# A change to a kernel

A Trainium2 kernel in raw Bass. Each change is traced through the code before it is run; then its result is given, and at the end why.

## The inputs

From the reference program:

~~~python
D_MODEL = 1024
BATCH = 1
SEQ = 512
DEPTH = 4
CHUNK = 64
N_META = 16
N_MIXERS = 4
EPS = 1e-6
NEG_INF = -1e30
ROPE_BASE = 10000.0
Q_BLOCK = 128
MLA_HEADS = 8
MLA_NOPE = 128
MLA_ROPE = 64
MLA_V = 128
MLA_QK = MLA_NOPE + MLA_ROPE
MLA_Q_LORA = 384
MLA_KV_LORA = 256
HGRN_EXPAND = 128
HGRN_HEADS = D_MODEL // HGRN_EXPAND
HGRN_DK = HGRN_EXPAND
HGRN_DV = D_MODEL // HGRN_HEADS
HGRN_CHUNK = 16
S5_GROUP = 16
S5_GROUPS = D_MODEL // S5_GROUP
S5_STATE = 64
S5_DT_MIN = 1e-3
S5_DT_MAX = 1e-1
RET_HEADS = 4
RET_DK = D_MODEL // RET_HEADS
RET_DV = 2 * RET_DK
FFN_HIDDEN = 2816
CONV_WIDTH = 3
N_MLA_L = (DEPTH + 3) // 4
N_HGRN_L = (DEPTH + 2) // 4
N_S5_L = (DEPTH + 1) // 4
N_RET_L = DEPTH // 4
kernel_name = "chunk_causal_hybrid_trunk"
F32 = jnp.float32
~~~

The reference program's inputs, by name, type and shape:

~~~text
x: float32 [1, 512, 1024]
meta_tokens: float32 [16, 1024]
norm_mix_g: float32 [4, 1024]
norm_ffn_g: float32 [4, 1024]
mla_w_down: float32 [1, 1024, 704]
mla_cq_norm_g: float32 [1, 384]
mla_ckv_norm_g: float32 [1, 256]
mla_w_uq: float32 [1, 384, 1536]
mla_w_ukv: float32 [1, 256, 2048]
mla_q_head_g: float32 [1, 192]
mla_k_head_g: float32 [1, 192]
mla_w_o: float32 [1, 1024, 1024]
hgrn_w_in: float32 [1, 1024, 4096]
hgrn_lb_logits: float32 [4, 1024]
hgrn_o_norm_g: float32 [1, 128]
hgrn_w_o: float32 [1, 1024, 1024]
s5_lam_re: float32 [1, 64, 64]
s5_lam_im: float32 [1, 64, 64]
s5_log_dt: float32 [1, 64]
s5_b_re: float32 [1, 64, 64, 16]
s5_b_im: float32 [1, 64, 64, 16]
s5_c_re: float32 [1, 64, 16, 64]
s5_c_im: float32 [1, 64, 16, 64]
s5_d: float32 [1, 1024]
s5_w_glu: float32 [1, 1024, 2048]
ret_w_in: float32 [1, 1024, 6144]
ret_gn_g: float32 [1, 2048]
ret_w_o: float32 [1, 2048, 1024]
ffn_w_up: float32 [4, 1024, 5632]
ffn_conv_w: float32 [4, 3, 5632]
ffn_conv_b: float32 [4, 5632]
ffn_w_down: float32 [4, 2816, 1024]
~~~

## The kernel

This version passes the check below. Parts that the changes do not touch are left out, as marked.

~~~python
from contextlib import ExitStack
import concourse.bass as bass
from concourse import mybir
F32 = mybir.dt.float32
F32R = mybir.dt.float32r
ALU = mybir.AluOpType
ACT = mybir.ActivationFunctionType
AX = mybir.AxisListType
P = 128
D = 1024
DT = D // P
SEQ, META = 512, 16
T = SEQ + META
# ... lines 14 to 20 left out
QB = SEQ // P
# ... lines 22 to 33 left out
RH, RDK, RDV = 4, 256, 512
# ... lines 35 to 43 left out
class Order:
    def __init__(self, sem, names, start=0):
        self.sem, self.names, self.start = sem, list(names), start
        self.index = {n: k for k, n in enumerate(self.names)}
        assert len(self.index) == len(self.names)
        self.at = 0
    def one(self, name):
        assert self.names[self.at] == name, (self.names[self.at], name)
        self.at = (self.at + 1) % len(self.names)
        return 1
    def step(self, name):
        self.one(name)
        return self.sem
    def done(self, name, round_=0):
        return round_ * len(self.names) + (self.start + self.index[name] + 1)
# ... lines 59 to 68 left out
def trunk(nc, a, stages):
# ... lines 70 to 74 left out
    with ctx:
        def sem(name):
            return ctx.enter_context(nc.semaphore(name))
# ... lines 78 to 99 left out
        ub = sb("ub", [P, 2, T + 2])
# ... lines 101 to 106 left out
        NW = (KT - 8) * 2
        work = sb("work", [P, NW, T], at=work_at)
# ... lines 109 to 116 left out
        tile_free = sem("tile_free")
# ... lines 118 to 136 left out
        def flat(g):
            return ps[:, g % 4].rearrange("p a b -> p (a b)")
# ... lines 139 to 145 left out
        def round_unit(act, u0, i=0, per=0):
# ... lines 147 to 152 left out
            act.activation(wr[:, s, 0].rearrange("p a b -> p (a b)"), raw[:, s, :], ACT.Copy).then_inc(hi_ready, 1)
        def split_unit(pool, u0, i=0, per=0):
# ... lines 155 to 158 left out
            pool.tensor_tensor(wr[:, s, 1].rearrange("p a b -> p (a b)"), raw[:, s, :],
                               wr[:, s, 0].rearrange("p a b -> p (a b)").bitcast(F32), ALU.subtract).then_inc(lo_ready, 1)
# ... lines 161 to 197 left out
            def one(name, ins, wait=True):
                ins.then_inc(o.sem, o.one((pre, name)))
                if wait:
                    dve.wait_ge(o.sem, o.done((pre, name), r))
# ... lines 202 to 234 left out
                        before={k: (tail_low.sem, tail_low.done("lo", 8 * n + k)) for k in range(DT) if t == 0})
# ... lines 236 to 261 left out
                act.sem_inc(tail_hi.sem, tail_hi.one("hi"))
                return
            act.activation(xs[:, m + 4 * i, 0], h[:, m + 4 * i], ACT.Copy, scale=gain_of(n, m, i))\
               .then_inc(tail_hi.sem, tail_hi.one("hi"))
# ... lines 266 to 270 left out
        def tail_low_(eng, n, m, i=0):
            eng.wait_ge(tail_hi.sem, tail_hi.done("hi", 8 * n + m + 4 * i))
            if n in unsplit:
                eng.sem_inc(tail_low.sem, tail_low.one("lo"))
                return
            eng.scalar_tensor_tensor(xs[:, m + 4 * i, 1], h[:, m + 4 * i], gain_of(n, m, i), xs[:, m + 4 * i, 0].bitcast(F32),
                                     ALU.mult, ALU.subtract).then_inc(tail_low.sem, tail_low.one("lo"))
        def last_stage_over(eng, n):
            eng.wait_ge(tail_sum.sem, tail_sum.done("summed", 8 * n + 7))
            eng.wait_ge(tail_low.sem, tail_low.done("lo", 8 * n + 7))
# ... lines 281 to 319 left out
            pe.wait_ge(up_low.sem, up_low.done(("lo", 1), end - 1))
            late = {KT - 2 + j: (up_low.sem, up_low.done(("lo", j), end)) for j in range(2)}
# ... lines 322 to 334 left out
        def ffn_dve(dve, n, layer, u0, g0, last):
# ... lines 336 to 341 left out
            def low(j, i, back):
                dve.wait_ge(up_act.sem, up_act.done(("hi", j), R + i - back))
                lo = hid[:, bass.ds(i * 2 + j - 2 * back, 1), 1].rearrange("p a b -> p (a b)")
                hi = hid[:, bass.ds(i * 2 + j - 2 * back, 1), 0].rearrange("p a b -> p (a b)")
                dve.tensor_tensor(lo, scr[:, 3], hi.bitcast(F32), ALU.subtract).then_inc(up_low.sem, up_low.one(("lo", j)))
# ... lines 347 to 382 left out
            dve.wait_ge(up_low.sem, up_low.done(("lo", 1), R + KT // 2 - 1))
            def down(m, i):
                dve.wait_ge(unit_done, ug + 3 * m + 3 + i * 12)
                if last:
                    hm = h[:, m + 4 * i, META:T]
                    dve.tensor_tensor(hm, flat(gg + m)[:, 0:SEQ], hm, ALU.add).then_inc(tile_free, 1)
# ... lines 389 to 411 left out
                           .then_inc(up_act.sem, up_act.one(("hi", j)))
# ... lines 413 to 446 left out
        def mla(n, u0, g0):
# ... lines 448 to 450 left out
            flat_work = work[:].rearrange("p a b -> p (a b)")
# ... lines 452 to 529 left out
            v_pe, v_act = sem("mla_v_pe"), sem("mla_v_act")
# ... lines 531 to 544 left out
            m_act = Order(sem("mla_m_act"), ["exp", "copy", "hi"])
            m_dve = Order(sem("mla_m_dve"), ["max", "less", "total", "inverse", "prob", "lo"])
# ... lines 547 to 550 left out
            def over(s, h):
                return {"V": lambda: (v_act, h + 1), "kn": lambda: (p_act.sem, p_act.done("kn", h)),
# ... lines 553 to 560 left out
                        "O3": lambda: (a_dve3.sem, a_dve3.done("lo3", h)), "TM": lambda: (m_act.sem, m_act.done("copy")),
                        "OM": lambda: (m_dve.sem, m_dve.done("lo"))}[s]()
            def pe_(pe):
# ... lines 564 to 574 left out
                def values(b):
# ... lines 576 to 578 left out
                    else:
                        pe.wait_ge(v_act, 1)
# ... lines 581 to 584 left out
                            pe.wait_ge(l_dve.sem, l_dve.done(("lo", 3 + k)))
# ... lines 586 to 592 left out
                    mm.then_inc(v_pe if b < QB else unit_done, 1)
                cq, ckv = [split[t] for t in range(3)], [split[t] for t in (3, 4)]
                lows = {k: (l_dve.sem, l_dve.done(("lo", k))) for k in range(3)}
# ... lines 596 to 658 left out
                def meta_turned(h):
                    free("TM", h)
                    pe.wait_ge(m_dve.sem, m_dve.done("prob"))
# ... lines 662 to 665 left out
                def meta_output(h):
                    free("OM", h)
                    pe.wait_ge(m_act.sem, m_act.done("copy"))
# ... lines 669 to 706 left out
                def last_cycle(h):
# ... lines 708 to 721 left out
                    pe.wait_ge(m_dve.sem, m_dve.done("lo"))
# ... lines 723 to 772 left out
            def dve_(dve):
# ... lines 774 to 794 left out
                        dve.wait_ge(l_act.sem, l_act.done(("hi", t)))
                        dve.tensor_tensor(split[t][1], lat[t], split[t][0].bitcast(F32), ALU.subtract)\
                           .then_inc(l_dve.sem, l_dve.one(("lo", t)))
# ... lines 798 to 824 left out
                dve.wait_ge(l_dve.sem, l_dve.done(("lo", 2)))
# ... lines 826 to 859 left out
                def low(b, h):
# ... lines 861 to 863 left out
                    dve.tensor_tensor(hid[:, h, 1, q0:q0 + P], line(f"O{b}", h)[:, 0:P], hid[:, h, 0, q0:q0 + P].bitcast(F32),
                                      ALU.subtract).then_inc(o.sem, o.one(f"lo{b}"))
                def meta_softmax(h):
# ... lines 867 to 869 left out
                    dve.reduce_max(small, three, AX.X, negate=True).then_inc(m_dve.sem, m_dve.one("max"))
                    dve.wait_ge(m_dve.sem, m_dve.done("max"))
                    dve.tensor_tensor(three, three, each(small), ALU.add).then_inc(m_dve.sem, m_dve.one("less"))
                def meta_share(h):
                    three = seen.rearrange("p (a b) -> p a b", b=META)
                    each = lambda v: v.rearrange("p (a b) -> p a b", b=1).broadcast_to([META, HEADS, META])
                    dve.wait_ge(m_act.sem, m_act.done("exp"))
                    dve.tensor_reduce(total, three, AX.X, ALU.add).then_inc(m_dve.sem, m_dve.one("total"))
                    dve.wait_ge(m_dve.sem, m_dve.done("total"))
                    dve.reciprocal(inverse, total).then_inc(m_dve.sem, m_dve.one("inverse"))
                    dve.wait_ge(m_dve.sem, m_dve.done("inverse"))
                    dve.tensor_tensor(three, three, each(inverse), ALU.mult).then_inc(m_dve.sem, m_dve.one("prob"))
                def meta_low(h):
                    three = lambda v: v.rearrange("p (a b) -> p a b", b=META)
                    dve.wait_ge(m_act.sem, m_act.done("hi"))
                    dve.tensor_tensor(hid[:, 0:HEADS, 1, 0:META], three(line("OM", h)[:, 0:HEADS * META]),
                                      hid[:, 0:HEADS, 0, 0:META].bitcast(F32), ALU.subtract).then_inc(m_dve.sem, m_dve.one("lo"))
# ... lines 887 to 930 left out
            def act_(act):
# ... lines 932 to 934 left out
                def one(o, name, out, x, func, **kw):
                    act.activation(out, x, func, **kw).then_inc(o.sem, o.one(name))
# ... lines 937 to 954 left out
                def values(b):
# ... lines 956 to 960 left out
                    act.activation(vt[0:R, b], flat(gV + b)[0:R], ACT.Copy).then_inc(v_act, 1)
# ... lines 962 to 1028 left out
                for h in range(HEADS):
# ... lines 1030 to 1036 left out
                    if last:
                        act.wait_ge(m_dve.sem, m_dve.done("less"))
# ... lines 1039 to 1068 left out
        def hgrn(n, u0, g0):
# ... lines 1070 to 1078 left out
            state = [misc[:, 128:256]] + [b_["ms"][:, QUARTER + k * P:QUARTER + (k + 1) * P] for k in range(QB - 1)]
# ... lines 1080 to 1082 left out
            scan_mask = ub[:, 0, 2:]
# ... lines 1084 to 1090 left out
            def numbered(seq, g):
                out = []
                for s in seq:
# ... lines 1094 to 1099 left out
            PER = gX1 - gX
            assert PER % 4 == 0
            epilogue, gO = numbered(A_SEQ, gX + PER * (HEADS - 1))
# ... lines 1103 to 1116 left out
            def flat(g):
                return ps[:, place(g) % 4].rearrange("p a b -> p (a b)")
# ... lines 1119 to 1148 left out
            def pe_(pe):
                first_tiles_pe(pe, n, u0, g0)
                x = split_tiles(xs, range(DT))
                def proj(s, r, i, g):
# ... lines 1153 to 1155 left out
                    pe.wait_ge(tile_free, g - 3 + i * PER)
                    slot = (u0 + UNIT_OF[s]) % RING
                    if r and s == "i":
                        project(pe, tile(g), slot, 0, x[:SPLIT], True, False)
                        for b in range(2, QB):
# ... lines 1161 to 1165 left out
                def squares(R, g):
                    pe.wait_ge(a_act.sem, a_act.done("sqo", R))
                    sums_pe(pe, place(g_of(("O", QB - 1), g)), SUMS, [(b_["sqo"], P)]).then_inc(a_pe.sem, a_pe.one("Q"))
                def output(b, r, i, g):
                    f = flat(g)
                    c = slice(META + b * P, META + (b + 1) * P)
                    pe.wait_ge(tile_free, opened(g) + i * PER)
                    pe.wait_ge(a_dve.sem, a_dve.done(("at", b), r + i))
                    pe.wait_ge(tile_free, g_of(("S", b - 1) if b else "OM", g) + 1 + i * PER)
# ... lines 1175 to 1177 left out
                def attend(s, r, i, g):
# ... lines 1179 to 1188 left out
                    pe.wait_ge(tile_free, opened(g) + i * PER)
                    f = flat(g)
                    if s == "VK":
                        pe.wait_ge(p_dve.sem, p_dve.done("q64", r + i))
                        for b in range(QB):
                            c = slice(META + b * P, META + (b + 1) * P)
# ... lines 1195 to 1197 left out
                        for b in range(QB):
                            c = slice(META + b * P, META + (b + 1) * P)
# ... lines 1200 to 1205 left out
                    elif s == "OM":
                        pe.wait_ge(tile_free, g_of("M", g) + 1 + i * PER)
# ... lines 1208 to 1212 left out
                    elif s[0] == "S":
                        b = s[1]
                        c = slice(META + b * P, META + (b + 1) * P)
                        for lv, (k_, q_) in enumerate((("kinv", "q16"), ("kt16", "q16"), ("k32", "q32"), ("k64", "q64"))):
                            mm = pe.matmul(f[:, lv * P:(lv + 1) * P], b_[k_][:, c], b_[q_][:, c], start=True, stop=True)
                        if b < QB - 1:
                            pe.wait_ge(tile_free, g_of("VK", g) + 1 + i * PER)
# ... lines 1220 to 1223 left out
                lows = {k: (a_pool.sem, a_pool.done("lo", k)) for k in (HEADS - 3, HEADS - 2)}
                def begin(m, k0, k1):
# ... lines 1226 to 1228 left out
                    project(pe, tile(gO + m), (uO + m) % RING, k0, y[k0:k1], k0 == 0, False,
                            before={k - k0: w for k, w in lows.items() if k0 <= k < k1})
                def last_head(s):
                    attend(s, HEADS - 1, 0, own.get(s, own[("O", QB - 1)]))
# ... lines 1233 to 1261 left out
                pe.wait_ge(last_low.sem, last_low.done("lo"))
# ... lines 1263 to 1268 left out
            def g_of(s, g):
                seq = epilogue if g >= gX + PER * (HEADS - 1) else body
                return [x for t, next_, x in seq if t == s and not next_][0]
            def dve_(dve):
                norm_dve(dve, n, g0)
                def bounds():
# ... lines 1275 to 1283 left out
                    for k in range(4):
                        small(f"sub{k}", L4[k], lm, ALU.subtract, L4[k])
# ... lines 1286 to 1300 left out
                def level(lv, R, d):
                    w, src, dst = ((16, ("q16", "kt16"), ("q32", "k32")), (32, ("q32", "k32"), ("q64", "k64")),
                                   (64, ("q64", "k64"), ("q128", "k128")))[lv]
                    nb = SEQ // (2 * w)
# ... lines 1305 to 1308 left out
                def proj(s, r, i, g):
# ... lines 1310 to 1323 left out
                    elif s == "e2":
# ... lines 1325 to 1329 left out
                        tt(b_["Et"].rearrange("p (a b) -> p a b", b=C), Gv[:, :, C - 1:C].broadcast_to([P, NC, C]), Gv,
                           ALU.subtract, "tail")
# ... lines 1332 to 1360 left out
                def attend(s, r, i, g):
                    R = r + i
                    f = flat(g)
# ... lines 1364 to 1378 left out
                    elif s == "Q":
                        dve.wait_ge(a_pe.sem, a_pe.done(s, R))
                        gq = g_of(("O", QB - 1), g)
                        mean_rsqrt(dve, place(gq), [SUMS], P, root, b_["sqo"], a_dve, "f", R, free=gq + 1 + i * PER)
                    elif s == "N":
# ... lines 1384 to 1386 left out
                        dve.wait_ge(tile_free, g + 1 + i * PER)
                    elif s == "F":
                        dve.wait_ge(a_pool.sem, a_pool.done("lo", R) - 1)
                        tt(b_["fac"], b_["o"], b_["gate"], ALU.mult, "gated", a_dve)
                        dve.wait_ge(a_dve.sem, a_dve.done("gated", R))
                        if r:
                            dve.wait_ge(a_act.sem, a_act.done("hi", R))
                            dve.tensor_tensor(hid[:, R, 1], b_["fac"], hid[:, R, 0].bitcast(F32), ALU.subtract)\
                               .then_inc(last_low.sem, last_low.one("lo"))
                    elif s[0] == "S":
# ... lines 1397 to 1401 left out
                        if b < QB - 1:
                            masked.then_inc(a_dve.sem, a_dve.one(("mk", b)))
                            dve.wait_ge(tile_free, g_of(("S", b - 1) if b else "OM", g) + 1 + i * PER)
# ... lines 1405 to 1407 left out
                        else:
                            masked.then_inc(tile_free, 1)
                            dve.wait_ge(tile_free, g + 1 + i * PER)
                        dve.tensor_reduce(at_[b % 2], mk.rearrange("p (l t) -> p t l", t=P), AX.X, ALU.add)\
                           .then_inc(a_dve.sem, a_dve.one(("at", b)))
                    else:
                        b = s[1]
                        c = slice(META + b * P, META + (b + 1) * P)
                        dve.wait_ge(a_pe.sem, a_pe.done(s, R))
                        out = dve.tensor_copy(b_["o"][:, c], f[:, 0:P])
                        if b < QB - 1:
# ... lines 1419 to 1423 left out
            def act_(act):
                last_stage_over(act, n)
# ... lines 1426 to 1428 left out
                def f(out, x, func, name, o=p_act, **kw):
                    act.activation(out, x, func, **kw).then_inc(o.sem, o.one(name))
                def v(name, count):
                    return b_[name][:, META:].rearrange("p (a b c) -> p a b c", b=2, c=count)
                def proj(s, r, i, g):
# ... lines 1434 to 1437 left out
                    if s in ("f", "q", "g"):
                        act.wait_ge(tile_free, g + 1 + i * PER)
# ... lines 1440 to 1455 left out
                    elif s == "e4":
                        act.wait_ge(p_dve.sem, p_dve.done("kt16", R))
                        for w, src, dst in ((16, ("q16", "kt16"), ("q32", "k32")), (32, ("q32", "k32"), ("q64", "k64")),
# ... lines 1459 to 1462 left out
                            f(v(dst[0], w)[:, :, 0], v(src[0], w)[:, :, 0], ACT.Copy, dst[0])
                            f(v(dst[1], w)[:, :, 1], v(src[1], w)[:, :, 1], ACT.Copy, dst[1])
                        f(b_["k128"][:, 0:META], b_["kt16"][:, 0:META], ACT.Copy, "k128m")
                def attend(s, r, i, g):
                    R = r + i
                    if s == "VK":
                        act.wait_ge(a_pe.sem, a_pe.done(s, R))
                        f(vt[:, 0:512], flat(g)[:, 0:512], ACT.Copy, "vt", a_act)
# ... lines 1471 to 1475 left out
                    elif s == "F":
                        act.wait_ge(a_dve.sem, a_dve.done("gated", R))
                        hi = hid[:, bass.ds(R, 1), 0].rearrange("p a b -> p (a b)")
                        f(hi, b_["fac"], ACT.Copy, "hi", a_act)
# ... lines 1480 to 1485 left out
            def pool_(pool):
# ... lines 1487 to 1491 left out
                def attend(s, r, i, g):
                    if s == "F" and not r:
                        pool.wait_ge(a_act.sem, a_act.done("hi", r + i))
                        hi = hid[:, bass.ds(r + i, 1), 0].rearrange("p a b -> p (a b)")
                        lo = hid[:, bass.ds(r + i, 1), 1].rearrange("p a b -> p (a b)")
                        pool.tensor_tensor(lo, b_["fac"], hi.bitcast(F32), ALU.subtract)\
                            .then_inc(a_pool.sem, a_pool.one("lo"))
# ... lines 1499 to 1501 left out
        def s5(n, u0, g0):
# ... lines 1503 to 1507 left out
            flat_work = work[:].rearrange("p a b -> p (a b)")
            cols = [0]
            def take(k):
                cols[0] += k
                return flat_work[:, cols[0] - k:cols[0]]
# ... lines 1513 to 1527 left out
            by_sin = [spare[:, (8 + 2 * (t % 2)) * T:(10 + 2 * (t % 2)) * T] for t in range(6)] +                 [flat_work[:, 0:2 * T], flat_work[:, 6 * T:8 * T]]
# ... lines 1529 to 1538 left out
            lre, lim, ldt, mag, zre, zim, sn, cs, ang, sh, dt, are, kk, rr, pp, t0 = (
                ub[:, 0, 2 + NPAIR * k:2 + NPAIR * (k + 1)] for k in range(16))
            mag4 = sn
            def table(row, k, count):
                return ub[:, row, 2 + NPAIR * k:2 + NPAIR * (k + count)].rearrange("p (m a) -> p m a", a=NPAIR)
            t1 = ub[:, 1, 2:2 + NPAIR]
# ... lines 1545 to 1578 left out
            def pe_(pe):
# ... lines 1580 to 1617 left out
                def outputs(t):
# ... lines 1619 to 1622 left out
                    for i in range(C):
                        col = (i % 2) * NC
                        for x in range(5):
                            if i == 0 and x == 3:
                                pe.wait_ge(scan_dve.sem, scan_dve.done("pb", t))
                            for q in range(Q):
                                rows = slice(32 * q, 32 * q + 32)
# ... lines 1630 to 1658 left out
                            {k: (g_dve.sem, g_dve.done(("lo", k))) for k in range(DT) if m == 0})
            def setup_dve(dve):
# ... lines 1661 to 1669 left out
                def exp(v, out, x):
                    ts((v, "k"), kk, x, LOG2E, ROUND, ALU.mult, ALU.add)
                    ts((v, "int"), kk, kk, ROUND, None, ALU.subtract, None)
# ... lines 1673 to 1690 left out
                ts("int", kk, kk, ROUND, None, ALU.subtract, None)
# ... lines 1692 to 1700 left out
                ts("are1", are, pre[:, 1], 1.0, None, ALU.subtract, None)
# ... lines 1702 to 1706 left out
                tt("num_im", zim, zim, t0, ALU.subtract)
# ... lines 1708 to 1718 left out
                tt("p2r", pre[:, 2], t0, t1, ALU.subtract)
# ... lines 1720 to 1724 left out
                tt(("p4", "r"), pre[:, 3:5], tw[0][:, 0:2], tw[1][:, 0:2], ALU.subtract)
                tt(("p4", "i"), pni[:, 3:5], tw[2][:, 0:2], tw[3][:, 0:2], ALU.add)
                ts("pnr", pnr, pre, -1.0, None, ALU.mult, None)
                for k in range(2):
# ... lines 1729 to 1731 left out
                    tt((f"sq{k}", "c"), cs, t0, t1, ALU.subtract)
# ... lines 1733 to 1746 left out
                tt(("f", "im"), fim, tw[2], tw[3], ALU.subtract)
                tt(("f", "ni"), fni, tw[3], tw[2], ALU.subtract)
            SHARE = {0: PIECES[0:3], 1: PIECES[3:5], 2: PIECES[5:7], 3: PIECES[7:9], 4: PIECES[9:11], 5: PIECES[11:12]}
            def setup_turns(dve, m):
                for lv, k in SHARE.get(m, ()):
                    N, at_ = (1 << lv, 1 << lv) if lv < 7 else (NC - P, P)
                    rows = NPAIR // max(1, N // 16) if lv < 7 else NPAIR
                    a_ = slice(k * rows, (k + 1) * rows)
# ... lines 1755 to 1757 left out
                    ops = ((c1, c0, cN, ALU.mult), (t, s0, sN, ALU.mult), (c1, c1, t, ALU.subtract),
                           (s1, s0, cN, ALU.mult), (t, c0, sN, ALU.mult), (s1, s1, t, ALU.add))
                    for x, (out, in0, in1, op) in enumerate(ops):
                        dve.tensor_tensor(out, in0, in1, op).then_inc(c_dve.sem, c_dve.one(("T", lv, k, x)))
                        if x in (1, 2, 4, 5):
                            dve.wait_ge(c_dve.sem, c_dve.done(("T", lv, k, x)))
            def by_pair_and_power():
# ... lines 1765 to 1768 left out
                def matrix(eng, o, t, dst, k, src, tables, names, half_a, half_b):
# ... lines 1770 to 1777 left out
                    for g in range(2):
                        rows = slice(S5P * g, S5P * (g + 1))
# ... lines 1780 to 1784 left out
            def dve_(dve):
                norm_dve(dve, n, g0, scr[:, 0, 32:])
                def one(o, name, ins):
                    ins.then_inc(o.sem, o.one(name))
# ... lines 1789 to 1801 left out
                def output_sums(t):
# ... lines 1803 to 1807 left out
                    for g in range(2):
                        rows = slice(S5P * g, S5P * (g + 1))
# ... lines 1810 to 1825 left out
                def low(t):
                    dve.wait_ge(g_act.sem, g_act.done(("hi", t)))
                    dve.tensor_tensor(hid[:, t, 1], gel, hid[:, t, 0].bitcast(F32), ALU.subtract)\
                       .then_inc(g_dve.sem, g_dve.one(("lo", t)))
# ... lines 1830 to 1838 left out
                def scans(t, between):
                    re, im = slice(0, T), slice(T, 2 * T)
# ... lines 1841 to 1843 left out
                    one(o, "wi", dve.tensor_tensor(turned[:, im], turned[:, im], crossed[:, re], ALU.subtract))
# ... lines 1845 to 1865 left out
                last_stage_over(dve, n)
# ... lines 1867 to 1883 left out
                for m in range(DT):
                    val, gate = gO + 2 * m, gO + 2 * m + 1
                    gated = work[:, 10]
# ... lines 1887 to 1889 left out
                    dve.tensor_tensor(halves(gated), tile(val), halves(work[:, 8 + m % 2]), ALU.mult).then_inc(tile_free, 1)
# ... lines 1891 to 1901 left out
            def load_lam(act):
                act.dma_start(ub[:, 0, 2:2 + 3 * NPAIR], a["s5_lam"]).then_inc(lam_in, 16)
            def act_(act):
                last_stage_over(act, n)
# ... lines 1906 to 1908 left out
                def inputs(t, some=range(Q)):
# ... lines 1910 to 1914 left out
                    for q in some:
                        for m in range(C):
                            act.activation(U[t % 3][32 * m:32 * m + 32, q * NC:(q + 1) * NC],
                                           av[t % 2][32 * q:32 * q + 32, (C - 1 - m) * NC:(C - m) * NC], ACT.Copy)\
                               .then_inc(u_copied, 1)
                def lags(t):
# ... lines 1921 to 1925 left out
                    for m in range(C):
                        act.activation(KT[t % 2][32 * m:32 * m + 32, :, 32 * (C - 1 - m):P],
                                       k_bank[0:32, 0:Q * P].rearrange("p (q s) -> p q s", q=Q)[:, :, 0:32 * (m + 1)], ACT.Copy)\
                           .then_inc(k_copied, 1)
                def decay(t):
# ... lines 1931 to 1934 left out
                    act.activation(R[t % 2][:, :, 1:], mag4[:, Q * t:Q * (t + 1)].rearrange("p (q n) -> p q n", n=1)
                                   .broadcast_to([P, Q, NC - 1]), ACT.Copy).then_inc(decay_made, 1)
                def transposed(t, c):
# ... lines 1938 to 1940 left out
                    act.activation(FT[:, c], ft_bank[:, 0:Q * P].rearrange("p (q s) -> p q s", q=Q), ACT.Copy).then_inc(ft_copied, 1)
                def outputs(t):
                    act.wait_ge(y_pe, t + 1)
                    if t:
                        act.wait_ge(g_dve.sem, g_dve.done(("lo", t - 1)))
# ... lines 1946 to 1949 left out
                    act.activation(hid[:, t, 0], gel, ACT.Copy).then_inc(g_act.sem, g_act.one(("hi", t)))
# ... lines 1951 to 1969 left out
                for m in range(DT):
# ... lines 1971 to 1974 left out
                    act.activation(halves(work[:, 8 + m % 2]), tile(gO + 2 * m + 1), ACT.Sigmoid).then_inc(o_act, 1)
# ... lines 1976 to 1978 left out
            def pool_(pool):
                last_stage_over(pool, n)
# ... lines 1981 to 2010 left out
        def ret(n, u0, g0):
            if "ret" not in stages:
                return {}
            flat_work = work[:].rearrange("p a b -> p (a b)")
            parts = hid[:, 8:].rearrange("p k a t -> p (k a) t")
            flat_parts = parts.rearrange("p a b -> p (a b)")
            qrot, krot = ([(parts[:, c + 2 * t], parts[:, c + 2 * t + 1]) for t in range(2)] for c in (0, 16))
            ra, rb, rc, rd = (work[:, k] for k in range(4, 8))
# ... lines 2019 to 2034 stand in the diff
            o = [spare[:, (8 + t) * T:(9 + t) * T] for t in range(4)]
            gate = [spare[:, (12 + t) * T:(13 + t) * T] for t in range(4)]
            PROJ = ["q0", "q1", "k0", "k1"] + [f"v{t}" for t in range(4)] + [f"g{t}" for t in range(4)]
            UNIT = {s: k for k, s in enumerate(PROJ)}
            HEAD = ["VA", "VB", "VM", "SM", "S01", "S23", "q0'", "q1'", "O0", "O1", "O2", "O3", "k0'", "k1'", "MEAN",
                    "v0'", "v1'", "v2'", "VAR", "v3'", "g0'", "g1'", "g2'", "g3'"]
            ALONE = [s for s in HEAD if s[-1] != "'"]
            PER = len(HEAD) + DT
            assert PER % 4 == 0
# ... lines 2044 to 2046 left out
            gE = gX + PER * (RH - 1) - DT
# ... lines 2048 to 2050 left out
            def walk(eng, project_, attend, out):
# ... lines 2052 to 2064 left out
                for k, s in enumerate(END):
                    if s[0] == "w":
                        m = int(s[1])
                        out(m, 0, RH - 2, uX + 12 + m // 2, gE + k - (RH - 2) * PER)
# ... lines 2069 to 2071 left out
                    out(m, RH - 1, 0, uO + m // 2, gO + m)
            consts_in, tab_in = sem("ret_consts"), sem("ret_tab")
            p_dve = Order(sem("ret_p_dve"), [c + x for c in "qk" for x in ("c", "d", "1", "a", "b", "2")])
            p_act = Order(sem("ret_p_act"), [f"silu{t}" for t in range(4)])
            a_pe = Order(sem("ret_a_pe"), ALONE + ["SPREAD"])
            a_act = Order(sem("ret_a_act"), [f"sq{t}" for t in range(4)] +
                          [f"hi{t}" for t in range(4)])
            a_dve = Order(sem("ret_a_dve"), ["S0", "S2"] + [f"o{t}" for t in range(4)] + ["s0", "s1", "s2"] +
                          [f"d{t}" for t in range(4)] + ["v0", "v1", "v2"] + [("f", s) for s in RSQRT] +
# ... lines 2081 to 2091 stand in the diff
                first_tiles_pe(pe, n, u0, g0)
                x = split_tiles(xs, range(DT))
                def proj(s, r, i, u, g):
                    if s in ("q0", "q1") and r == 0:
                        return
                    pe.wait_ge(lo_ready, u + 1 + i * 16)
                    pe.wait_ge(tile_free, g - 3 + i * PER)
                    project(pe, tile(g), u % RING, 0, x, True, True, unit_done)
                    if r and s == "v3":
# ... lines 2101 to 2104 left out
                def attend(s, r, i, g, seq):
                    R = r + i
                    pe.wait_ge(tile_free, g - 3 + i * PER)
                    f = flat(g)
# ... lines 2109 to 2117 left out
                    elif s == "SM":
                        pe.wait_ge(r_dve.sem, r_dve.done("klo1", R))
                        for c, q0, q1 in ((0, META, T), (512, 0, META)):
                            for t in range(2):
                                for k_, q_ in PRODUCTS:
                                    mm = pe.matmul(f[0:META, c:c + q1 - q0], krot[t][k_][:, 0:META], qrot[t][q_][:, q0:q1],
                                                   start=t == 0 and (k_, q_) == PRODUCTS[0], stop=t == 1 and (k_, q_) == PRODUCTS[2])
                    elif s[0] == "S":
                        for j in range(2):
                            b = int(s[1 + j])
                            k0 = META + b * P
                            for t in range(2):
                                for k_, q_ in PRODUCTS:
                                    mm = pe.matmul(f[:, j * 512:j * 512 + T - k0], krot[t][k_][:, k0:k0 + P], qrot[t][q_][:, k0:T],
                                                   start=t == 0 and (k_, q_) == PRODUCTS[0], stop=t == 1 and (k_, q_) == PRODUCTS[2])
                    elif s[0] == "O":
                        t = int(s[1])
                        d = slice(t * P, (t + 1) * P)
# ... lines 2136 to 2147 stand in the diff
                                mm = pe.matmul(f[:, b * P:SEQ], vb[v_][:, d], st_parts[b][s_], start=False,
                                               stop=b == QB - 1 and (v_, s_) == PRODUCTS[2])
                    elif s == "MEAN":
                        pe.wait_ge(a_dve.sem, a_dve.done("s2", R))
                        for q in range(2):
                            mm = pe.matmul(tile(g)[:, q], ones[:], fac[:, q * HALF:(q + 1) * HALF], start=True, stop=True)
                    else:
                        pe.wait_ge(a_dve.sem, a_dve.done("v2", R))
                        mm = sums_pe(pe, g, SUMS, [(scr[:, 0], P)])
                    mm.then_inc(a_pe.sem, a_pe.one(s))
                def out(m, r, i, u, g):
# ... lines 2159 to 2161 left out
                    pe.wait_ge(tile_free, g - 3 + i * PER)
                    project(pe, tile(g), u % RING, 4 * (m % 2), split_tiles(hid, range(4)), True, True,
                            unit_done if m % 2 else out_even, split)
                    if m == DT - 2 and isinstance(i, int) and r == 0:
                        spread(RH - 1, g + i * PER - (END.index("w6") - END.index("VAR")))
                walk(pe, proj, attend, out)
            def g_of(s, g, seq):
                return g - (seq.index("O0") - seq.index(s))
            def dve_(dve):
                norm_dve(dve, n, g0)
                def one(order, name, ins):
                    ins.then_inc(order.sem, order.one(name))
                def lows(c, r):
                    for t, x in enumerate((rc, ra)):
                        dve.wait_ge(r_act.sem, r_act.done(f"{c}hi{t}", r))
                        hi, lo = (qrot if c == "q" else krot)[t]
                        one(r_dve, f"{c}lo{t}", dve.tensor_tensor(lo, x, hi.bitcast(F32), ALU.subtract))
                def rope(c, r):
# ... lines 2180 to 2183 left out
                    one(p_dve, c + "1", dve.tensor_tensor(rc, rc, rd, ALU.subtract))
# ... lines 2185 to 2189 left out
                def proj(s, r, i, u, g):
                    R = r + i
                    dst = {"q0": ra, "q1": rb, "k0": ra, "k1": rb}.get(s)
                    if s == "k0":
                        lows("q", R)
# ... lines 2195 to 2201 left out
                    if s in ("q1", "k1"):
                        dve.wait_ge(tile_free, g + 1 + i * PER)
# ... lines 2204 to 2207 left out
                    elif s == "g3":
                        lows("k", R)
                def attend(s, r, i, g, seq):
                    R = r + i
                    f = flat(g)
                    dve.wait_ge(a_pe.sem, a_pe.done(s, R))
                    if s in ("VA", "VB"):
                        for k in range(2):
                            blk = k + 2 * (s == "VB")
                            dve.wait_ge(v_act.sem, v_act.done(f"v{blk}", R))
                            hi, lo = vtok(blk, r)
# ... lines 2219 to 2234 stand in the diff
                        one(a_dve, f"S{b}", dve.tensor_tensor(st[b], f[:, 0:w], mask[:, 0:w], ALU.mult))
                        dve.tensor_tensor(st[b + 1], f[:, 512:512 + w - P], mask[:, 0:w - P], ALU.mult).then_inc(tile_free, 1)
                        if b == 2:
                            for k in range(QB):
                                dve.wait_ge(s_act.sem, s_act.done(f"st{k}", R))
                                hi, lo = st_parts[k]
                                one(t_dve, f"st{k}", dve.tensor_tensor(lo, st[k], hi.bitcast(F32), ALU.subtract))
                    elif s[0] == "O":
                        t = int(s[1])
                        one(a_dve, f"o{t}", dve.tensor_copy(o[t][:, 0:META], f[:, 512:512 + META]))
                        dve.tensor_copy(o[t][:, META:], f[:, 0:SEQ]).then_inc(tile_free, 1)
                        if t == 3:
                            dve.wait_ge(tile_free, g + 1 + i * PER)
# ... lines 2248 to 2250 left out
                    elif s == "MEAN":
                        dve.tensor_scalar(halves(mu), tile(g), 1.0 / RDV, None, ALU.mult).then_inc(tile_free, 1)
                        dve.wait_ge(tile_free, g + 1 + i * PER)
                        for t in range(4):
                            one(a_dve, f"d{t}", dve.tensor_tensor(o[t], o[t], mu, ALU.subtract))
                        if r == 0:
                            rope("k", 1 + i)
                    else:
                        mean_rsqrt(dve, g, [SUMS], RDV, fac[:, 0:QUARTER], ub[:, 1, 2:], a_dve, "f", R)
# ... lines 2260 to 2265 left out
                def finish(dve, R, g, i):
                    dve.wait_ge(p_act.sem, p_act.done("silu3", R))
                    dve.wait_ge(a_pe.sem, a_pe.done("SPREAD", R))
                    for t in range(4):
                        col = gn[:, 4 * R + t:4 * R + t + 1] if isinstance(R, int) else gn[:, bass.ds(R * 4 + t, 1)]
# ... lines 2271 to 2278 left out
                    dve.wait_ge(tile_free, g + 1 + i * PER)
# ... lines 2280 to 2294 left out
                def proj_(s, r, i, u, g):
                    proj(s, r, i, u, g)
                    if r and s == "v0":
# ... lines 2298 to 2304 left out
            def act_(act):
                last_stage_over(act, n)
                act.dma_start(mask, a["ret_mask"]).then_inc(consts_in, 16)
                act.dma_start(gn, a["ret_gn"]).then_inc(consts_in, 16)
                act.dma_start(tab, a["ret_tab"][0]).then_inc(tab_in, 16)
                def f(out, x, func, name, order=a_act, **kw):
                    act.activation(out, x, func, **kw).then_inc(order.sem, order.one(name))
                def proj(s, r, i, u, g):
# ... lines 2313 to 2315 left out
                    elif s == ("v0" if r else "k1"):
                        rounded("k", r + i)
                    if s[0] == "g":
                        t = int(s[1])
                        act.wait_ge(tile_free, g + 1 + i * PER)
# ... lines 2321 to 2323 left out
                def rounded(c, R):
                    for t, x in enumerate((rc, ra)):
                        act.wait_ge(p_dve.sem, p_dve.done(c + "12"[t], R))
                        f((qrot if c == "q" else krot)[t][0], x, ACT.Copy, f"{c}hi{t}", r_act)
                def highs(R):
                    for t in range(4):
                        act.wait_ge(a_dve.sem, a_dve.done(f"z{t}", R))
                        f(hid[:, t, 0], o[t], ACT.Copy, f"hi{t}")
                def attend(s, r, i, g, seq):
                    R = r + i
                    if s in ("VA", "VB"):
                        act.wait_ge(a_pe.sem, a_pe.done(s, R))
                        for k in range(2):
                            blk = k + 2 * (s == "VB")
                            f(vtok(blk, r)[0], flat(g)[:, 512 * k:512 * k + 512], ACT.Copy, f"v{blk}", v_act)
                        if s == "VA" and r == 0:
                            act.wait_ge(p_dve.sem, p_dve.done("k2", R))
                            act.dma_start(tab, a["ret_tab"][bass.ds(i + 1, 1)].rearrange("a p c t -> p (a c) t"))\
# ... lines 2342 to 2353 stand in the diff
                                act.wait_ge(tile_free, g + 1 + i * PER)
                            else:
                                act.wait_ge(a_dve.sem, a_dve.done(f"S{b}", R))
                            f(st_parts[b][0], st[b], ACT.Copy, f"st{b}", s_act)
                    elif s == "MEAN":
                        for t in range(4):
                            act.wait_ge(a_dve.sem, a_dve.done(f"d{t}", R))
                            f(scr[:, t], o[t], ACT.Square, f"sq{t}")
                def out(m, r, i, u, g):
                    if m % 2 == 0:
                        round_unit(act, u + AHEAD, i, 16)
                    if m == DT - 1 and isinstance(i, int) and r == 0:
                        act.wait_ge(unit_done, uO)
                        highs(RH - 1)
                    if r:
                        tail_hi_(act, n + 1, m, tile_free, g + 1)
# ... lines 2370 to 2375 stand in the diff
                        pool.tensor_tensor(hid[:, t, 1], o[t], hid[:, t, 0].bitcast(F32), ALU.subtract)\
                            .then_inc(a_pool.sem, a_pool.one(f"lo{t}"))
                def proj(s, r, i, u, g):
                    split_unit(pool, u + AHEAD, i, 16)
                    if r and s == "g0":
                        lows(i)
                def out(m, r, i, u, g):
                    if m % 2 == 0:
                        split_unit(pool, u + AHEAD, i, 16)
                    if m == DT - 1 and isinstance(i, int) and r == 0:
                        lows(RH - 1)
# ... lines 2387 to 2392 left out
        def _(sp):
# ... lines 2394 to 2407 left out
            for m in range(DT):
                sp.wait_ge(tile_free, g0 + LAST_TILES[kind] + m + 1)
                if kind != "ffn" or DEBUG:
                    sp.wait_ge(tail_low.sem, tail_low.done("lo", 8 * len(at) + m))
                sp.dma_start(a["out"][m * P:(m + 1) * P], h[:, m, META if a["out"].shape[1] == SEQ else 0:]).then_inc(out_written, 16)
# ... lines 2413 to 2421 left out
        def _(dve):
            dve.sem_inc(tile_free, 4)
            dve.memset(sqsum[:], 0.0).then_inc(sum_cleared, 1)
            dve.memset(ub[:, :, 0:2], 0.0).then_inc(pads, 1)
# ... lines 2426 to 2539 left out
def _ret_units(z):
    import numpy as np
    w = np.asarray(z["ret_w_in"][0])
    q, k, v, g = (_blocks(x) for x in np.split(w, [RH * RDK, 2 * RH * RDK, 2 * RH * RDK + RH * RDV], 1))
# ... lines 2544 to 2552 left out
def _ret_arrays(z):
# ... lines 2554 to 2561 left out
    mask = np.arange(T)[None] >= np.arange(P)[:, None]
    return {"ret_tab": np.stack(tabs), "ret_mask": mask, "ret_gn": _cols(z["ret_gn_g"][0])}
# ... lines 2564 to 2615 left out
def kernel(**inputs):
# ... lines 2617 to 2626 left out
    a["out"] = nc.dram_tensor("out_0", (D, SEQ), F32, kind="ExternalOutput").ap()
# ... lines 2628 to 2630 left out
~~~

## The check

Each version is built for the chip and then run in the instruction-level simulator with its race detector on. The run must end, and the outputs must be finite and agree with the reference within bounds. A version can fail by a data race, a semaphore race, a deadlock, NaN or inf, wrong values, a read of memory that it has not written, or a refusal by the build. The simulator fills memory that was never written with NaN and refuses most reads of bytes that still belong to an earlier tile.

## Change 1, to the kernel above

~~~diff
--- before.py
+++ after.py
@@ -2019,16 +2019,19 @@
             tab = work[:, 8:12]
             vfm = [work[:, 12 + t] for t in range(4)]
             def vtok(b, r):
-                if b == QB:
-                    return [parts[0:META, 26 + k, 0:RDV] for k in range(2)]
                 return [(xs if r == RH - 1 else hid)[:, b, k, 0:RDV] for k in range(2)]
-            gn = flat_work[:, 16 * T + 2560:16 * T + 2576]
+            gn = flat_work[:, 21 * T + 1808:21 * T + 1824]
+            STACK, at_rows = 80, [slice(32 * k, 32 * k + META) for k in range(3)]
+            vm = parts[0:STACK, 20, 0:RDV]
+            vm_raw, vm_low = work[0:STACK, 20, 0:RDV], work[0:META, 26, 0:RDV]
+            stm_low = work[0:META, 27]
             st_ = flat_work[:, 21 * T:25 * T]
             starts = (0, 512, 896, 1152)
             st = [st_[:, s:s + SEQ - b * P] for b, s in enumerate(starts)]
-            stm = st_[0:META, 1280:1280 + T]
+            stm_raw = st_[0:STACK, 1280:1280 + T]
+            stm_tmp = ub[0:META, 0, 2:2 + META]
             st_parts = [[flat_parts[:, c * T + s:c * T + s + SEQ - b * P] for c in (12, 21)] for b, s in enumerate(starts)]
-            stm_parts = [flat_parts[0:META, c * T + 1280:c * T + 1280 + T] for c in (12, 21)]
+            stm = flat_parts[0:STACK, 21 * T + 1280:21 * T + 1280 + T]
             PRODUCTS = ((0, 0), (0, 1), (1, 0))
             mask = work[:, 25]
             fac, mu = work[:, 26], work[:, 27]
@@ -2081,11 +2084,13 @@
                           ["n0", "n1", "z0", "n2", "z1", "z2", "z3"])
             r_act = Order(sem("ret_r_act"), ["qhi0", "qhi1", "khi0", "khi1"])
             r_dve = Order(sem("ret_r_dve"), ["qlo0", "qlo1", "klo0", "klo1"])
-            v_act = Order(sem("ret_v_act"), [f"v{b}" for b in range(QB + 1)])
+            v_act = Order(sem("ret_v_act"), [f"v{b}" for b in range(QB)])
+            m_act = Order(sem("ret_m_act"), ["v0", "v1", "v2", "seq0", "seq2", "seq1", "meta0", "meta2", "meta1"])
+            m_dve = Order(sem("ret_m_dve"), ["meta", "lows"])
+            stacked = sem("ret_stacked")
             v_dve = Order(sem("ret_v_dve"), ["lo0", "lo2"])
-            s_act = Order(sem("ret_s_act"), ["seq", "meta"] + [f"st{b}" for b in range(QB)])
-            s_dve = Order(sem("ret_s_dve"), ["meta"])
-            t_dve = Order(sem("ret_t_dve"), ["mlo"] + [f"st{b}" for b in range(QB)])
+            s_act = Order(sem("ret_s_act"), [f"st{b}" for b in range(QB)])
+            t_dve = Order(sem("ret_t_dve"), [f"st{b}" for b in range(QB)])
             a_pool = Order(sem("ret_a_pool"), [f"lo{t}" for t in range(4)])
             out_even = sem("ret_out_even")
             def pe_(pe):
@@ -2136,12 +2141,10 @@
                         if t == 0:
                             pe.wait_ge(tile_free, g_of("VM", g, seq) + 1 + i * PER)
                             pe.wait_ge(t_dve.sem, t_dve.done("st3", R))
-                        vm = vtok(QB, r)
-                        for v_, s_ in PRODUCTS:
-                            pe.matmul(f[:, 512:512 + META], vm[v_][:, d], stm_parts[s_][:, SEQ:T],
-                                      start=(v_, s_) == PRODUCTS[0], stop=(v_, s_) == PRODUCTS[2])
-                        for v_, s_ in PRODUCTS:
-                            pe.matmul(f[:, 0:SEQ], vm[v_][:, d], stm_parts[s_][:, 0:SEQ], start=(v_, s_) == PRODUCTS[0], stop=False)
+                            pe.wait_ge(m_act.sem, m_act.done("meta1", R))
+                            pe.wait_ge(stacked, 2)
+                        pe.matmul(f[:, 512:512 + META], vm[:, d], stm[:, SEQ:T], start=True, stop=True)
+                        pe.matmul(f[:, 0:SEQ], vm[:, d], stm[:, 0:SEQ], start=True, stop=False)
                         for b in range(QB):
                             vb = vtok(b, r)
                             for v_, s_ in PRODUCTS:
@@ -2219,16 +2222,17 @@
                             ins = dve.tensor_tensor(lo, f[:, 512 * k:512 * k + 512], hi.bitcast(F32), ALU.subtract)
                             ins.then_inc(tile_free, 1) if k else one(v_dve, f"lo{blk}", ins)
                     elif s == "VM":
-                        dve.wait_ge(v_act.sem, v_act.done(f"v{QB}", R))
-                        hi, lo = vtok(QB, r)
-                        dve.tensor_tensor(lo, f[0:META, 0:512], hi.bitcast(F32), ALU.subtract).then_inc(tile_free, 1)
+                        dve.wait_ge(m_act.sem, m_act.done("v1", R))
+                        dve.tensor_tensor(vm_low, f[0:META, 0:512], vm[0:META].bitcast(F32), ALU.subtract).then_inc(tile_free, 1)
                     elif s == "SM":
-                        hi, lo = stm_parts
-                        one(s_dve, "meta", dve.tensor_tensor(stm[:, SEQ:T], f[0:META, 512:512 + META], mask[0:META, 0:META], ALU.mult))
-                        dve.wait_ge(s_act.sem, s_act.done("seq", R))
-                        dve.tensor_tensor(lo[:, 0:SEQ], f[0:META, 0:512], hi[:, 0:SEQ].bitcast(F32), ALU.subtract).then_inc(tile_free, 1)
-                        dve.wait_ge(s_act.sem, s_act.done("meta", R))
-                        one(t_dve, "mlo", dve.tensor_tensor(lo[:, SEQ:T], stm[:, SEQ:T], hi[:, SEQ:T].bitcast(F32), ALU.subtract))
+                        dve.tensor_tensor(stm_tmp, f[0:META, 512:512 + META], mask[0:META, 0:META], ALU.mult)\
+                           .then_inc(m_dve.sem, m_dve.one("meta"))
+                        dve.wait_ge(m_act.sem, m_act.done("seq2", R))
+                        dve.tensor_tensor(stm_low[:, 0:SEQ], f[0:META, 0:512], stm[0:META, 0:SEQ].bitcast(F32), ALU.subtract)\
+                           .then_inc(tile_free, 1)
+                        dve.wait_ge(m_act.sem, m_act.done("meta0", R))
+                        dve.tensor_tensor(stm_low[:, SEQ:T], stm_tmp, stm[0:META, SEQ:T].bitcast(F32), ALU.subtract)\
+                           .then_inc(m_dve.sem, m_dve.one("lows"))
                     elif s[0] == "S":
                         b = int(s[1])
                         w = SEQ - b * P
@@ -2342,12 +2346,21 @@
                                .then_inc(tab_in, 16)
                     elif s == "VM":
                         act.wait_ge(a_pe.sem, a_pe.done(s, R))
-                        f(vtok(QB, r)[0], flat(g)[0:META, 0:512], ACT.Copy, f"v{QB}", v_act)
+                        act.wait_ge(stacked, 2)
+                        for k in range(2):
+                            f(vm[at_rows[k]], flat(g)[0:META, 0:512], ACT.Copy, f"v{k}", m_act)
+                        act.wait_ge(tile_free, g + 1 + i * PER)
+                        f(vm[at_rows[2]], vm_low, ACT.Copy, "v2", m_act)
                     elif s == "SM":
                         act.wait_ge(a_pe.sem, a_pe.done(s, R))
-                        f(stm_parts[0][:, 0:SEQ], flat(g)[0:META, 0:512], ACT.Copy, "seq", s_act)
-                        act.wait_ge(s_dve.sem, s_dve.done("meta", R))
-                        f(stm_parts[0][:, SEQ:T], stm[:, SEQ:T], ACT.Copy, "meta", s_act)
+                        for k in (0, 2):
+                            f(stm[at_rows[k], 0:SEQ], flat(g)[0:META, 0:512], ACT.Copy, f"seq{k}", m_act)
+                        act.wait_ge(tile_free, g + 1 + i * PER)
+                        f(stm[at_rows[1], 0:SEQ], stm_low[:, 0:SEQ], ACT.Copy, "seq1", m_act)
+                        for k in (0, 2):
+                            f(stm[at_rows[k], SEQ:T], stm_tmp, ACT.Copy, f"meta{k}", m_act)
+                        act.wait_ge(m_dve.sem, m_dve.done("lows", R))
+                        f(stm[at_rows[1], SEQ:T], stm_low[:, SEQ:T], ACT.Copy, "meta1", m_act)
                     elif s in ("S01", "S23"):
                         for b in (0, 1) if s == "S01" else (2, 3):
                             if b % 2:
@@ -2370,6 +2383,9 @@
                         tail_square_(act, n + 1, m)
                 walk(act, proj, attend, out)
             def pool_(pool):
+                last_stage_over(pool, n)
+                pool.memset(vm_raw, 0.0).then_inc(stacked, 1)
+                pool.memset(stm_raw, 0.0).then_inc(stacked, 1)
                 def lows(R):
                     for t in range(4):
                         pool.wait_ge(a_act.sem, a_act.done(f"hi{t}", R))
~~~

### Trace

1. The diff, hunk by hunk.
- Buffers: `vtok(QB)` at parts 26/27 goes. `gn` moves from 20T+448 to `21 * T + 1808`. New or redefined are `vm`/`vm_raw` (row 20, partitions 0:80), `vm_low` (work 26), `stm_low` (work 27), `stm`/`stm_raw` (21T+1280, 528 columns, 80 partitions) and `stm_tmp` (`ub` row 0, columns 2:18).
- Semaphores: `v_act` loses its fifth name; `m_act` (9 names), `m_dve` (2) and `stacked` are added; `s_dve`, `s_act` "seq"/"meta" and `t_dve` "mlo" go.
- PE, step O: six matmuls over META become two over 80 rows, with waits on `meta1` and `stacked`.
- DVE VM and SM: lows go to `vm_low` and `stm_low`.
- ACT VM and SM: copies are stacked at partitions 0, 32, 64.
- Pool: `last_stage_over` and two memsets.

2. Do `work` and `parts` name the same bytes? The `work_at` line is left out. `NW = (KT - 8) * 2` equals the row count of `hid[:, 8:]`, and the old code used `st_` at 21T as the input of an in-place low in `flat_parts` at 21T. They alias, so each memset through `work` covers exactly `vm` or `stm`.

3. Layout. `st_` is 4T = 2112 columns. The four `st` take 0..1280, `stm` takes 1280..1808, `gn` 1808..1824. The st lows end at 1280. Krot is parts 16..19, so row 20 holds only `vm` once `gn` has left. The mask is row 25. `vfm` and the st highs stay in 12..15. No overlap appears among `st`, `stm`, `gn`, `vm`, krot and the mask.

4. Values. `vm` rows 0:16 and 32:48 hold the high part and 64:80 the low. `stm` rows 0:16 and 64:80 hold the high part and 32:48 the low. The 80-row product is hi·hi + hi·lo + lo·hi, the old PRODUCTS. Rows 16:32 and 48:64 must be finite: the memsets cover 80 rows by 512 and by 528 columns. No later printed write touches those gaps, so they stay zero through all four heads.

5. Accumulation in O: `f[:, 512:528]` is one matmul, start and stop. `f[:, 0:SEQ]` starts with vm·stm, then the unchanged block matmuls use start=False. The two groups lie in different banks, so neither start clears the other's bits.

6. Legality. Pool writes SBUF only, from partition 0. ACT writes 16 partitions starting at 0, 32 or 64 from inputs at 0; the s5 code already copies `k_bank[0:32]` to `KT[32 * m:...]`. DVE's two-SBUF-input `lows` starts both inputs in quadrant 0, which avoids the different-quadrant case in the Trainium skill's VectorE page. Does writing zeros as F32 under an F32R operand trip the build? Zero is unchanged by rounding, and the other writes to `vm` and `stm` are F32R ACT outputs. No printed line shows a refusal; this stays a small risk.

7. Name order. ACT issues v0, v1, v2; then `for k in (0, 2)` gives seq0, seq2; then seq1; meta0, meta2; meta1. That is the list, nine per head. DVE issues meta, lows. Head 0: `done("v1")` = 2, seq2 = 5, meta0 = 7, meta1 = 9. Head 1 adds 9 (11, 14, 16, 18) and head 3 adds 27, ending at 36. `lows` is 2, 4, ... 8. The Order assertion holds.

8. VM, cross-engine. ACT waits for PE's VM and `stacked` 2, then reads bank 0 twice. DVE waits v1 before reading the same bank, so PSUM reads do not collide. DVE writes `vm_low` and increments `tile_free`; ACT waits `g + 1 + i * PER`, then writes v2. The following DVE step writes neither `vm_low` nor `vm`.

9. SM. DVE "meta" reads bank 1 of the tile while ACT reads bank 0, so they are disjoint. DVE then waits seq2 and reads bank 0. ACT waits the tile's release, writes seq1 and copies `stm_tmp` twice. DVE waits meta0 and reads rows 0:16 while ACT's meta2 writes rows 64:80. ACT waits `lows`, then writes meta1. Each wait is met by an instruction that needs nothing later, so there is no cycle.

10. Is `stm_tmp` ordered for ACT, which waits only `tile_free` while its writer increments `m_dve`? The increment ACT waits for sits on the DVE instruction after the writer. The skill's PSUM page calls VectorE's queue strict FIFO and fires attached updates on completion. It does not spell out that the later completion covers the earlier write. For the race detector, the printed PE step gives evidence: v's first lows increment only `v_dve`, while PE's t == 0 block before reading them waits on `tile_free` and `t_dve`; whether a left-out PE line waits on `v_dve` cannot be seen. DVE's own re-read in `lows` has the same chain, through ACT's meta0. This is the most delicate order in the change.

11. Reuse of 26/27. At O3 and MEAN, DVE writes `fac` and `mu`. Had ACT read the lows by then? DVE waits `a_pe` for the O step, and PE waited meta1 before O0, after v2 and seq1. In the other direction, VM of head R+1 overwrites `fac`; `a_pe.done("VM", R + 1)` is beyond MEAN, VAR and SPREAD of head R. Closed both ways.

12. Reuse of `vm`, `stm` and `stm_tmp`. ACT's v0 at head R+1 waits PE's VM, issued after O3 of R, and matmuls complete in program order. DVE's meta at R+1 waits PE's SM, itself after PE's wait for meta1 of R. Closed by those two waits.

13. `ub` row 0: does anyone hold live data there in ret? The printed ret uses only `ub[:, 1, 2:]` as rsqrt scratch. `norm_dve`'s default scratch is left out; hgrn calls it the same way and keeps its scan mask in row 0, and the norm precedes SM on DVE. Columns 0:2, the pads, are untouched.

14. Memsets against the previous stage. Pool first runs `last_stage_over(pool, n)`, the gate ACT uses before its DMAs into `work`. Can that gate hang? Its increments belong to the earlier tail; s5's Pool begins the same way, ahead of its later splits. PE's first units were split earlier, AHEAD of use. Readers wait `stacked` 2, and both increments come from Pool alone, so both memsets are complete. The value never falls, so repeated waits in the loop pass.

15. Removed waits. `s_dve` meta is replaced by the SM `tile_free` wait, `mlo` by `lows` then meta1, and v4 by v1. PE keeps VM's `tile_free` and st3. `gn` keeps its `consts_in` DMA; its new bytes have no other printed writer.

16. Weighing. No fault was found on any printed path. The riskiest new access is ACT's read of `stm_tmp` behind `act.wait_ge(tile_free, g + 1 + i * PER)`, closed by the release attached to the later DVE subtract. What remains is an unseen user of `ub` row 0 or row 20, and the F32 zero fill below an F32R operand. The version is expected to pass.

Verdict before the run: it passes the check (chance of passing: 82 in 100).

### Result

The version read memory that it had not written, or went out of bounds.

~~~text
RuntimeError: Attempt to read data for sbuf tensor hid_51 (id: 8) accessed memory that's potentially conflicting with
  - work_64 (line 87, 
~~~

## Trying a fix

The message, cut after `line 87, `, says that a read through `hid` met bytes still owned by `work`. `vm` and `stm` are views of `hid`, but Pool zeroes them through `vm_raw` and `stm_raw`, views of `work`. ACT then writes only rows 0:16, 32:48 and 64:80 through `hid`. The first 80-row matmul at O0 therefore also reads rows 16:32 and 48:64, whose last writer is `work`; their zeros are right in value, but not in ownership. Both operands carry the slip, set off by the two `pool.memset` lines. The repair can supply a write of all 80 rows through `vm` and `stm`. An in-place `tensor_tensor` after the memsets does it with an F32R output, as `split_unit` and the st lows already produce, and asks nothing new of `memset`. Readers must count it.

~~~diff
--- before.py
+++ after.py
@@ -2143,5 +2143,5 @@
                             pe.wait_ge(t_dve.sem, t_dve.done("st3", R))
                             pe.wait_ge(m_act.sem, m_act.done("meta1", R))
-                            pe.wait_ge(stacked, 2)
+                            pe.wait_ge(stacked, 4)
                         pe.matmul(f[:, 512:512 + META], vm[:, d], stm[:, SEQ:T], start=True, stop=True)
                         pe.matmul(f[:, 0:SEQ], vm[:, d], stm[:, 0:SEQ], start=True, stop=False)
@@ -2347,5 +2347,5 @@
                     elif s == "VM":
                         act.wait_ge(a_pe.sem, a_pe.done(s, R))
-                        act.wait_ge(stacked, 2)
+                        act.wait_ge(stacked, 4)
                         for k in range(2):
                             f(vm[at_rows[k]], flat(g)[0:META, 0:512], ACT.Copy, f"v{k}", m_act)
@@ -2387,4 +2387,7 @@
                 pool.memset(vm_raw, 0.0).then_inc(stacked, 1)
                 pool.memset(stm_raw, 0.0).then_inc(stacked, 1)
+                pool.wait_ge(stacked, 2)
+                pool.tensor_tensor(vm, vm_raw, vm_raw, ALU.add).then_inc(stacked, 1)
+                pool.tensor_tensor(stm, stm_raw, stm_raw, ALU.add).then_inc(stacked, 1)
                 def lows(R):
                     for t in range(4):
~~~

Every row that the matmuls read is now last written through `hid`, and zero plus zero stays zero. Pool waits for both memsets before reading them; ACT and PE wait for 4, the total of Pool's increments, so no count hangs. The adds read and write the same bytes element for element, as the st lows do. The remaining risk is a second fault behind the first: the order of `stm_tmp`, or a left-out user of row 20 or `ub` row 0. Chance of passing: 80 in 100.

The patched version passed the check.

The run confirms that `vm` and `stm`, once written over all 80 rows through `hid`, pass the check; the patched version was not run on a chip. The adds rewrite zeros that already stood there, so the patch quiets the check and leaves the values as they were. Readers now wait for two more Pool instructions. Neither add was tested alone.

## Why change 1 failed

The rule comes from the check's text: for most reads, bytes have to be last written through the same tensor that reads them. Before the change, each printed `stm_parts` and `vtok` operand was written over its full read range through the tensor that the matmul reads, `hid` or, for the blocks of the last head, `xs`. On a chip the zeros would already be there, ordered by `stacked`, so this failure is the checker's only (not run).

The trace in hindsight. Step 2 found the decisive fact and closed on it: "They alias, so each memset through `work` covers exactly `vm` or `stm`." It assumed that equal addresses suffice, where the name of the last writer had to be compared with the name of the reader.

Step 4 then completed the evidence without using it: "No later printed write touches those gaps." So the gaps stay under `work`. The definitions of `vm` and `vm_raw`, with `at_rows` covering 48 of 80 partitions, show this before any run.

Step 14 is right about when the memsets finish, but it too did not ask under which tensor they write. Step 16's doubt about the F32 fill named another danger: the failing version got past the build with that fill, and the run stopped on ownership. Its "No fault was found on any printed path" was false, since the printed O matmuls read the gap rows that `work` had written last, and its riskiest access, ACT's read of `stm_tmp`, was not where the run stopped.

To carry over. When two tensors overlay the same bytes, check for every byte an operand reads, padding and gaps between partitions included, that its last write before the read goes through the same tensor as the read.
